# A change to a kernel

A Trainium2 kernel in raw Bass. Each change is traced through the code before it is run; then its result is given, and at the end why.

## The inputs

From the reference program:

~~~python
D_MODEL = 2048
BATCH = 1
SEQ = 256
DEPTH = 2
CHUNK = 64
EPS = 1e-6
D_MIX = D_MODEL
D_LRU = D_MIX // 2
LRU_BLOCKS = 16
LRU_BLOCK = D_LRU // LRU_BLOCKS
CONV_WIDTH = 4
LRU_C = 8.0
HEAD_DIM = 64
N_Q_HEADS = (D_MIX - D_LRU) // HEAD_DIM
N_KV_HEADS = 2
Q_PER_KV = N_Q_HEADS // N_KV_HEADS
Q_DIM = N_Q_HEADS * HEAD_DIM
KV_DIM = N_KV_HEADS * HEAD_DIM
IN_COLS = 2 * D_LRU + Q_DIM + 2 * KV_DIM
WINDOW = 128
WINDOW_CHUNKS = WINDOW // CHUNK
S5_GROUP = 16
S5_GROUPS = D_MODEL // S5_GROUP
S5_STATE = 64
D_FF = 4 * D_MODEL
N_EVEN = (DEPTH + 1) // 2
N_ODD = DEPTH // 2
NEG_INF = -1e30
kernel_name = "hybrid_rglru_swa_sink_s5_trunk"
~~~

The reference program's inputs, by name, type and shape:

~~~text
x: float32 [1, 256, 2048]
mix_norm_e: float32 [1, 2048]
w_in_e: float32 [1, 2048, 3328]
conv_w: float32 [1, 4, 1024]
conv_b: float32 [1, 1024]
lru_wa: float32 [1, 16, 64, 64]
lru_ba: float32 [1, 1024]
lru_wx: float32 [1, 16, 64, 64]
lru_bx: float32 [1, 1024]
lru_lambda: float32 [1, 1024]
q_gain: float32 [1, 64]
k_gain: float32 [1, 64]
sinks: float32 [1, 16]
w_out_e: float32 [1, 2048, 2048]
mix_norm_o: float32 [1, 2048]
s5_lam_re: float32 [1, 128, 64]
s5_lam_im: float32 [1, 128, 64]
s5_log_step: float32 [1, 128]
s5_b_re: float32 [1, 128, 64, 16]
s5_b_im: float32 [1, 128, 64, 16]
s5_c_re: float32 [1, 128, 16, 64]
s5_c_im: float32 [1, 128, 16, 64]
s5_d: float32 [1, 2048]
w_glu: float32 [1, 2048, 4096]
ffn_norm: float32 [2, 2048]
w_up: float32 [2, 2048, 8192]
w_down: float32 [2, 8192, 2048]
~~~

## The kernel

This version passes the check below. Parts that the changes do not touch are left out, as marked.

~~~python
from contextlib import ExitStack, contextmanager
import math
import concourse.bass as bass
from concourse import mybir
F32 = mybir.dt.float32
F32R = mybir.dt.float32r
ACT = mybir.ActivationFunctionType
ALU = mybir.AluOpType
AX = mybir.AxisListType
P = 128
D = 2048
L = 256
KC = D // P
EPS = 1e-6
DL = D // 2
LC = DL // P
NKV = 2
NH = 2 * LC + NKV
HD = 64
CH = 64
NCH = L // CH
QKV0 = 2 * DL
LRU_C = 8.0
FF = 4 * D
QTR = FF // D
UK = 4
NU = KC // UK
TW = 2 * P
NT = 64
TPC = 4
SH = 16
CT = 4
NC4 = L // CT
NSLOT = 6
S_IN, S_OUT, S_DIR, S_COS, S_SIN, S_ALL = 0, 512, 1024, 1280, 1536, 2048
TWO_PI_INV = 1.0 / (2.0 * math.pi)
MAGIC = 1.5 * 2.0 ** 23
PI_HI = 6.28125
PI_MID = 0.0019350051879882812
# ... lines 40 to 45 stand in the diff
P_GT = P_XB + 4
P_OUT = P_GT + 4
P_MLP0 = P_OUT + 8
P_GLU = P_MLP0 + 16 * QTR
P_MLP1 = P_GLU + 16
SLOT_SUM, SLOT_WIDE, SLOT_Q = 1, 4, 5
ATT0 = 6
GATE0 = ATT0 + 2 * LC
G_MIX0, G_MIX1, G_FF0, G_FF1, C_D, C_CW, C_CB = 0, 16, 32, 48, 64, 80, 112
N_PCOL = 120
C_BA, C_BX, C_LAM, C_QG, C_KG = 0, 8, 16, 24, 25
N_PCOL2 = 26
N_PAR = 20
class Tally:
    def __init__(self, sem, value=0):
        self.sem, self.start, self.count, self.seen = sem, value, 0, 0
    @property
    def value(self):
        return self.start + self.count
    def skip(self, n):
        self.count += n
        self.seen += n
    def inc(self, ins):
        ins.then_inc(self.sem, 1)
        self.skip(1)
    def wait(self, eng, n=1):
        self.skip(n)
        eng.wait_ge(self.sem, self.value)
    def again(self, eng):
        eng.wait_ge(self.sem, self.value)
@contextmanager
def trips(eng, n, *per_trip):
    entry = [t.value for t, _ in per_trip]
    seen = [t.seen for t, _ in per_trip]
    with eng.Fori(0, n) as i:
        for (t, k), at in zip(per_trip, entry):
            t.start, t.count = at + i * k, 0
        yield i
        for (t, k), was in zip(per_trip, seen):
            assert t.seen - was == k, (t.sem, t.seen - was, k)
    for (t, k), at, was in zip(per_trip, entry, seen):
        t.start, t.count, t.seen = at + n * k, 0, was + n * k
def trunk_kernel(nc, x, mix_norm_e, w_in_e, conv_w, conv_b, lru_wa, lru_ba, lru_wx, lru_bx, lru_lambda,
                 q_gain, k_gain, sinks, w_out_e, mix_norm_o, s5_lam_re, s5_lam_im, s5_log_step,
                 s5_b_re, s5_b_im, s5_c_re, s5_c_im, s5_d, w_glu, ffn_norm, w_up, w_down, out):
    w_in, w_out, w_gl = w_in_e[0], w_out_e[0], w_glu[0]
    ctx = ExitStack()
    with ctx:
        def sb(name, shape, dt=F32, on=ctx):
            return on.enter_context(nc.sbuf_tensor(name, shape, dt))
        def sem(name):
            return ctx.enter_context(nc.semaphore(name))
        par_d = nc.dram_tensor("s5_params", (KC, P, S_ALL), F32, kind="Internal").ap()
        u_d = nc.dram_tensor("s5_u", (KC, P, L), F32, kind="Internal").ap()
        y_d = nc.dram_tensor("s5_y_d", (KC, P, L), F32, kind="Internal").ap()
        xT = sb("xT", [P, KC, L])
        with ExitStack() as o:
            slot = sb("slot", [P, 4, S_ALL], on=o)
        A1 = sb("A1", [P, KC, 2 * L], F32R)
        with ExitStack() as o:
            xc = sb("xc", [P, LC, L], on=o)
            lr = sb("lr", [P, LC, L], on=o)
            s5w = sb("s5w", [P, 20, NT], on=o)
            prow = sb("prow", [N_PCOL, P], on=o)
            prow2 = sb("prow2", [N_PCOL2, P], on=o)
            lrow = sb("lrow", [P, P], on=o)
            srow = sb("srow", [1, 2 * NT + 2 * LC], on=o)
        A2 = sb("A2", [P, KC, 2 * L], F32R)
        raw = sb("raw", [P, NU, UK, TW])
        Wh = sb("Wh", [P, NU, UK, TW], F32R)
        Wl = sb("Wl", [P, NU, UK, TW], F32R)
        with ExitStack() as o:
            xin = sb("xin", [P, 2, D], on=o)
        with ExitStack() as o:
            bc = sb("bc", [P, 2, 2, KC * HD], on=o)
            lamp = sb("lamp", [P, 2, NT, CT], on=o)
            ep = sb("ep", [P, 2, NT, CT], on=o)
            t4 = sb("t4", [P, 4, TPC, SH, CT], on=o)
# ... lines 124 to 127 left out
        with ExitStack() as o:
            us = sb("us", [P, KC, TPC, NC4], on=o)
            us2 = sb("us2", [P, 4, TPC, NC4], on=o)
            ab = sb("ab", [P, 2, 2, TPC, 2, NC4], on=o)
# ... lines 132 to 152 left out
        rsel = sb("rsel", [NP2, NH, HD], F32R)
# ... lines 154 to 166 left out
        with ExitStack() as o:
            cti = sb("cti", [P, 2, TPC, HD + 2 * SH], on=o)
# ... lines 169 to 185 left out
        ps = ctx.enter_context(nc.psum_tensor("ps", [P, 4, 512], F32))
        px = ctx.enter_context(nc.psum_tensor("px", [P, 4, 512], F32))
# ... lines 188 to 212 left out
        pair_read = sem("pair_read")
# ... lines 214 to 230 left out
        s5_small = sem("s5_small")
        s5_inverse = sem("s5_inverse")
        lru_sp = sem("lru_sp")
        xb_ready = sem("xb_ready")
        g_ready = sem("g_ready")
        conv_done = sem("conv_done")
        gates_mm = sem("gates_mm")
        gates_sg = sem("gates_sg")
        lru_u = sem("lru_u")
        lru_sq = sem("lru_sq")
        lru_a = sem("lru_a")
        lru_m2 = sem("lru_m2")
        lru_m = sem("lru_m")
        lru_h = sem("lru_h")
        lru_y = sem("lru_y")
        qk_sq = sem("qk_sq")
        qk_sum = sem("qk_sum")
        qk_var = sem("qk_var")
        qk_root = sem("qk_root")
        qk_norm = sem("qk_norm")
        qk_wide = sem("qk_wide")
        q_normed = sem("q_normed")
        kd_ready = sem("kd_ready")
        v_t = sem("v_t")
        v_ready = sem("v_ready")
        scored = sem("scored")
        maxed = sem("maxed")
        expd = sem("expd")
        probs = sem("probs")
        p_t = sem("p_t")
        p_copied = sem("p_copied")
        att_o = sem("att_o")
        d_zero = sem("d_zero")
        d_loaded = sem("d_loaded")
        ct_mm = sem("ct_mm")
        ct_ready = sem("ct_ready")
        bp_ready = sem("bp_ready")
        cti_ident = sem("cti_ident")
        win_ready = sem("win_ready")
        kd1_ready = sem("kd1_ready")
        k_mm = sem("k_mm")
        kx_ready = sem("kx_ready")
        wout_ready = sem("wout_ready")
        uc_ready = sem("uc_ready")
        pp_zero = sem("pp_zero")
        last_squares = sem("last_squares")
        rss_ready = sem("rss_ready")
        us_ready = sem("us_ready")
        s5_v = sem("s5_v")
        s5_rot = sem("s5_rot")
        s5_z = sem("s5_z")
        s5_rho = sem("s5_rho")
        s5_g = sem("s5_g")
        s5_p = sem("s5_p")
        s5_sum = sem("s5_sum")
        s5_y = sem("s5_y")
        s5_ge = sem("s5_ge")
        s5_hi = sem("s5_hi")
        zeroed = sem("zeroed")
        out_t = sem("out_t")
        out_c = sem("out_c")
        block = ctx.enter_context(nc.Block())
        braw = bc[:, 0].rearrange("p k (j h) -> p k j h", h=SH)
        craw = bc[:, 1].rearrange("p k (c n) -> p k c n", c=KC)
        kshift = bc.rearrange("p w k (c n) -> p (w k) c n", c=KC)
        kdir = stg.rearrange("p b (c n) -> p (b c) n", n=TPC * HD)
        identg = ident.rearrange("p (t g h) -> p g t h", t=TPC, g=2)
        W = [s5w[:, k, :] for k in range(20)]
        step, a, hb, tmp, s2, c2, ac, ea, th = W[:9]
        lre, lim = lcol[:, 0, :], lcol[:, 1, :]
        em1, mask, t1, t2_, sinb, cosb, X, Y = W[9:17]
        cr, ci, n2 = coef[:, 0, :], coef[:, 1, :], W[19]
        S = [ls[:, k, :] for k in range(6)]
        def steps_of(c):
            return slice(TPC * c, TPC * c + TPC)
        def win_bank():
            return px[:, 0:2, 0:4 * (HD + SH)].rearrange("p b (t n) -> p b t n", t=2)
        def ct_bank():
# ... lines 309 to 316 stand in the diff
            return px[:, 1, :].rearrange("p (t k n) -> p t k n", t=TPC, k=2)
        def g_bank():
            return px[:, 3, :].rearrange("p (t k n) -> p t k n", t=TPC, k=2)
        def glu_unit(u):
            s, h = divmod(u, 2)
            return s, (P_GLU + h) % 2
        def slot_of(c):
            n = c % NSLOT
            return slot[:, n, :] if n < 4 else slot_last[:, :] if n == 4 else slot_over_sums[:, :]
        def cos_of(c):
            return slot_of(c)[:, S_COS:S_SIN].rearrange("p (t n) -> p t n", t=TPC).unsqueeze(2)\
                .to_broadcast([P, TPC, 2, NC4])
        def sin_of(c):
            return slot_of(c)[:, S_SIN:S_ALL].rearrange("p (t k n) -> p t k n", t=TPC, k=2)
        root18 = pb[0:NH, 0].rearrange("p n q -> p (n q)")[:, 0:L]
        def out_unit(u):
            return (u // 2, 2 + u % 2) if u < 8 else (u % 4, (u - 8) // 4)
        def out_banks(p):
            b = 2 * ((P_OUT + p) % 2)
            return ps[:, b:b + 2, :] if p < 2 else px[:, 2 * (p - 2):2 * (p - 2) + 2, :]
        def squares_of(j, c):
            return pt[:, j % 2].rearrange("p n q -> p (n q)")[:, c * L:c * L + L]
        def wide_root(half):
            return px[:, half // 2, (half % 2) * L:(half % 2) * L + L]
        def out_before(j):
            return {6: range(5), 7: range(5, 6), 8: range(6, 8)}[j]
        def sum_bank(n):
            return px[:, 0 if n == 3 else 3, 0:L]
        def prepared_at(c):
            return 4 + 41 * c // 15
        def gain(col):
            return pcol[:, bass.ds(col, 1)]
        def double_pairs(eng, n_pairs, body, *per_pair, first=0, last=0):
            for j in range(first):
                body(j, j % 2)
            mid = (n_pairs - first - last) // 2
            if mid:
                with trips(eng, mid, *per_pair) as i:
                    body(i * 2 + first, 0)
                    body(i * 2 + (first + 1), 1)
            for j in range(n_pairs - last, n_pairs):
                body(j, j % 2)
        @block.sync
        def _(sp):
            def load_pair(g, wide, row0, col0, turn=0):
                for s in range(NU):
                    if not (isinstance(g, int) and g == 0):
                        sp.wait_ge(lo_split, (g - 1) * NU + (s + 1))
                    src = wide[bass.ds(row0 + (s + turn) % NU * UK * P, UK * P), bass.ds(col0, TW)]
                    sp.dma_start(raw[:, s], src.rearrange("(c p) n -> p c n", p=P)).then_inc(landed[s], 16)
            def load_mlp(g0, layer, quarters=QTR):
                with sp.Fori(0, quarters) as q:
                    with sp.Fori(0, 8) as j:
                        load_pair(q * 16 + j + g0, w_up[layer], 0, q * D + j * TW)
                    with sp.Fori(0, 8) as j:
                        load_pair(q * 16 + j + (g0 + 8), w_down[layer], q * D, j * TW)
            def load_x(b):
                sp.dma_start(xin[:, :, bass.ts(b, 512)], x[0].rearrange("(a p) d -> p a d", p=P)[:, :, bass.ts(b, 512)])\
                    .then_inc(x_loaded[b], 16)
            def load_first(u):
                s, h = divmod(u, 2)
                if u >= NU:
                    sp.wait_ge(lo_split, u - NU + 1)
                src = w_in[s * UK * P:(s + 1) * UK * P, QKV0 + h * TW:QKV0 + (h + 1) * TW]
                sp.dma_start(raw[:, u % NU], src.rearrange("(c p) n -> p c n", p=P)).then_inc(landed[u % NU], 16)
            load_x(0)
            load_first(0)
            load_x(1)
            load_first(1)
            load_first(2)
            load_x(2)
            load_first(3)
            load_x(3)
            for u in range(NU, 2 * NU):
                load_first(u)
            load_pair(P_Q + 2, w_in, 0, 2 * TW + QKV0)
            sp.wait_ge(zeroed, 1)
            for k, w in enumerate((lru_wa, lru_wx)):
# ... lines 395 to 415 left out
            def load_slot(c):
                if c >= NSLOT:
                    sp.wait_ge(s5_y, c - NSLOT + 1)
                sp.dma_start(slot_of(c), par_d[c]).then_inc(slot_loaded[c % NSLOT], 16)
# ... lines 420 to 424 left out
            def load_glu(u):
                s, h = divmod(u, 2)
                sp.wait_ge(lo_split, P_GLU * NU + u - NU + 1)
                src = w_gl[s * UK * P:(s + 1) * UK * P, h * D:h * D + TW]
                sp.dma_start(raw[:, u % NU], src.rearrange("(c p) n -> p c n", p=P)).then_inc(landed[u % NU], 16)
            def load_third(s):
                sp.wait_ge(lo_split, (P_GLU + 1) * NU + s + 1)
# ... lines 432 to 453 left out
            load_pair(P_GLU + 3, w_gl, 0, TW + D)
            with sp.Fori(2, 8) as j:
                for h in range(2):
                    load_pair(j * 2 + (h + P_GLU), w_gl, 0, j * TW + h * D)
# ... lines 458 to 465 left out
        def _(pe):
            mm = nc.tensor.matmul
            pe.wait_ge(consts, 1)
            pe.wait_ge(gain_loaded, 16)
            nc.tensor.transpose(px[:, 3, 0:KC], prow[0:KC, :], ident[0:KC, 0:KC]).then_inc(gain_t, 1)
            def channels_major(i):
# ... lines 472 to 475 left out
                for c in range(2):
                    for a in range(2):
                        last = nc.tensor.transpose(px[:, i % 3, c * L + a * P:c * L + a * P + P],
                                                   xin[:, a, bass.ts(2 * i + c, P)], ident[:, :])
                last.then_inc(xt_done, 1)
            def first_unit(u):
# ... lines 482 to 484 left out
                for t in range(2):
                    for c in range(UK):
                        k = s * UK + c
                        cols = slice(t * P, t * P + P)
                        wide = lambda: mm(ps[:, 2 * h + t, :], Wh[:, u % NU, c, cols], A1[:, k, :],
                                          start=(k == 0), stop=(k == KC - 1))
                        half = lambda: mm(ps[:, 2 * h + t, 0:L], Wl[:, u % NU, c, cols], A1[:, k, 0:L],
# ... lines 492 to 499 left out
            def pair(g, d, A, ready=None, base=0, per_unit=0, turn=0, beside=None, freed=None):
                b = 2 * d
                if freed is not None:
                    pe.wait_ge(pair_read, freed)
                elif not (isinstance(g, int) and g < 2):
                    pe.wait_ge(pair_read, g - 1)
                for s in range(NU):
# ... lines 507 to 509 left out
                    for t in range(2):
                        for c in range(UK):
# ... lines 512 to 514 left out
                            wide = lambda: mm(ps[:, b + t, :], Wh[:, s, c, cols], A[:, k, :],
                                              start=(n == 0), stop=(n == KC - 1))
                            half = lambda: mm(ps[:, b + t, 0:L], Wl[:, s, c, cols], A[:, k, 0:L],
# ... lines 518 to 527 left out
            def channel_sum(n):
                pe.wait_ge(squared, 8 * n - (n > 3))
                mm(sum_bank(n), ones[:, :], ss[:, 0], start=True, stop=False)
                mm(sum_bank(n), ones[:, :], ss[:, 1], start=False, stop=True).then_inc(rms_sum, 1)
# ... lines 532 to 535 left out
            def parameters():
                pe.wait_ge(gain_ready, 1)
                pe.wait_ge(par_loaded, 16 * N_PAR)
                row = px[:, 3]
# ... lines 540 to 544 left out
                for g in range(2):
                    mm(row[64 * g:64 * g + 64, 274:274 + NT], ones[0:1, 0:64], steps[:, g], start=True, stop=True)
                    last = mm(row[64 * g:64 * g + 64, 274 + NT:274 + NT + LC], ones[0:1, 0:64], snk[:, g],
# ... lines 548 to 565 left out
            for a in range(2):
                last = mm(sum_bank(1)[:, bass.ts(a, P)], ones[:, :], sq[:, a, 0:P], start=True, stop=True)
            last.then_inc(rms_sum, 1)
            def head_sums(j):
                pe.wait_ge(qk_sq, j + 1)
                for c in range(2 if j < 4 else 1):
                    i = 2 * j + c
                    last = mm(px[0:NH, 3, L:2 * L], hsel[:, 16 - 2 * i:16 - 2 * i + NH], squares_of(j, c),
# ... lines 574 to 581 left out
            def values():
                for w in range(3):
                    last = nc.tensor.transpose(px[:, 2, w * P:w * P + P], kvT[:, 1, w * CH:w * CH + P], ident[:, :])
                last.then_inc(v_t, 1)
            def widen(i, half):
                return mm(px[:, half // 2, (half % 2) * L:(half % 2) * L + L],
                          rsel[:, 2 * i:2 * i + 2, :].rearrange("p h n -> p (h n)"), root_parts[:, :],
                          start=True, stop=True)
            def scores(i):
# ... lines 591 to 595 left out
                for n in range(NCH):
                    for h in range(2):
# ... lines 598 to 600 left out
                        last = mm(px[half, i % 2, n * P:n * P + nk], qT[half, i, n * CH:n * CH + CH],
                                  kd[half, i // 4, k0:k0 + nk], start=True, stop=True)
                last.then_inc(scored, 1)
            def transpose_probs(i):
# ... lines 605 to 607 left out
                for n in range(NCH):
                    nk = P if n else CH
                    last = nc.tensor.transpose(px[0:nk, 2, n * P:n * P + P], pb[:, i % 2, n, 0:nk], ident[:, :])
                last.then_inc(p_t, 1)
            def weigh_values(i):
# ... lines 613 to 615 left out
                for n in range(NCH):
                    for h in range(2):
                        nk = P if n else CH
                        last = mm(px[64 * h:64 * h + 64, 3, n * CH:n * CH + CH],
# ... lines 620 to 622 left out
            def gates(c):
# ... lines 624 to 629 left out
                for k in range(2):
                    last = mm(px[:, c % 2, k * L:k * L + L], wax[:, k, c, :], xc[:, c, :], start=True, stop=True)
# ... lines 632 to 658 left out
            for u in range(4 * NU):
                p, s = out_unit(u)
                if u == 0:
                    pe.wait_ge(pair_read, P_OUT - 1)
                if u == 2:
                    pe.wait_ge(pair_read, P_OUT)
# ... lines 665 to 670 left out
                for t in range(2):
                    for c in range(UK):
                        k = s * UK + c
                        cols = slice(t * P, t * P + P)
                        start, stop = (s, c) == (2, 0), (s, c) == (1, UK - 1)
                        wide = lambda: mm(out_banks(p)[:, t, :], Wh[:, u % NU, c, cols], A2[:, k, :], start=start, stop=stop)
                        half = lambda: mm(out_banks(p)[:, t, 0:L], Wl[:, u % NU, c, cols], A2[:, k, 0:L],
                                          start=False, stop=False)
                        if stop:
                            half()
                            last = wide()
                        else:
                            wide()
                            last = half()
                last.then_inc(unit_done, 1)
            for j in range(4):
                pair(P_OUT + 4 + j, (P_OUT + j) % 2, A2, freed=P_OUT + 1 + j if j < 2 else None)
            def s5_c_columns(c):
                if c == 0:
                    pe.wait_ge(bc_loaded, 64)
                if c >= 1:
                    pe.wait_ge(ct_ready, c)
                for k in range(2):
                    for g in range(2):
                        last = mm(ct_bank()[64 * g:64 * g + 64, k, :], craw[:, k, c, :], identg[:, g], start=True, stop=True)
                last.then_inc(ct_mm, 1)
            def s5_rows_and_kernels(c):
                pe.wait_ge(bp_ready, c + 1)
                pe.wait_ge(ct_ready, c + 1)
                if c == 0:
                    pe.wait_ge(cti_ident, 2)
                if c >= 1:
                    pe.wait_ge(win_ready, c)
                    pe.wait_ge(kx_ready, c)
                for t in range(TPC):
                    for k in range(2):
                        for g in range(2):
                            own = slice(64 * g, 64 * g + 64)
                            n = k * (HD + SH)
                            last = mm(win_bank()[own, t // 2, t % 2, n:n + HD + SH],
                                      bp[own, c % 2, k, t].rearrange("p h j -> p (h j)"),
                                      cti[own, c % 2, t, k * SH:k * SH + HD + SH], start=True, stop=True)
                last.then_inc(k_mm, 1)
            def prepare(n):
                for c in range(KC):
                    if n == prepared_at(c):
                        s5_c_columns(c)
                    if n == prepared_at(c) + 1:
                        s5_rows_and_kernels(c)
            def mlp(g0, a1_at, a1_unit, a2_at, norm, last_hook=None, hook=None):
                def up(j, d, q=0, quarter0=True):
                    pair(q * 16 + j + g0, (g0 + d) % 2, A1, a1_ready, a1_at, a1_unit)
                    if quarter0 and isinstance(j, int) and j == 0:
                        channel_sum(norm)
                def down(j, d, q=0):
                    pair(q * 16 + j + (g0 + 8), (g0 + d) % 2, A2, a2_ready, q * 8 + a2_at, 2)
                if hook:
                    for q in range(QTR - 1):
                        for j in range(8):
                            up(j, j % 2, q, q == 0)
                            hook(q * 16 + j)
                        for j in range(8):
                            down(j, j % 2, q)
                            hook(q * 16 + 8 + j)
                else:
                    double_pairs(pe, 8, up, first=2)
                    double_pairs(pe, 8, down)
                    with pe.Fori(1, QTR - 1) as q:
                        double_pairs(pe, 8, lambda j, d: up(j, d, q, False))
                        double_pairs(pe, 8, lambda j, d: down(j, d, q))
                double_pairs(pe, 8, lambda j, d: up(j, d, QTR - 1, False))
                def last_down(j, d):
                    if last_hook and isinstance(j, int):
                        last_hook(j)
                    down(j, d, QTR - 1)
                double_pairs(pe, 8, last_down, last=2 if last_hook else 0)
            mlp(P_MLP0, 8, 2, 16, 2, hook=prepare)
# ... lines 748 to 761 stand in the diff
                pe.wait_ge(s5_sum, c + 1)
                if c >= 1:
                    pe.wait_ge(s5_ge, c)
                direct = slot_of(c)[:, S_DIR:S_COS].rearrange("p (t n) -> p t n", t=TPC)
                for t in range(TPC):
                    for g in range(2):
                        own = slice(64 * g, 64 * g + 64)
                        mm(y_bank()[own, t, :], direct[own, t], us2[own, c % 4, t, :], start=True, stop=False)
                    for k in range(2):
                        for g in range(2):
                            own = slice(64 * g, 64 * g + 64)
                            n = S_OUT + (2 * t + k) * HD
                            last = mm(y_bank()[own, t, :], slot_of(c)[own, n:n + HD], pp[own, c % 2, 0, t, k, 0:NC4],
                                      start=False, stop=(k == 1))
                last.then_inc(s5_y, 1)
            def position_sum(squares, first, last):
                for k in range(2):
                    for j in range(CT):
                        done = mm(sum_bank(3)[:, 0:NC4], comb[:, (CT - j) % CT:(CT - j) % CT + P], squares[:, k, j::CT],
                                  start=first and (k, j) == (0, 0), stop=last and (k, j) == (1, CT - 1))
                return done
            pe.wait_ge(squared, 23)
            position_sum(ss, True, False)
            pe.wait_ge(last_squares, 1)
            position_sum(cross[:, (P_GLU - 1) % 2], False, True).then_inc(rms_sum, 1)
            pe.wait_ge(rms_var, 3)
            def glu_piece(n):
                u, t = divmod(n, 2)
# ... lines 790 to 795 stand in the diff
                for c in range(UK):
                    k = s * UK + c
                    cols = slice(t * P, t * P + P)
                    wide = lambda: mm(ps[:, 2 * d + t, :], Wh[:, u % NU, c, cols], A2[:, k, :],
                                      start=(k == 0), stop=(k == KC - 1))
                    half = lambda: mm(ps[:, 2 * d + t, 0:L], Wl[:, u % NU, c, cols], A2[:, k, 0:L],
                                      start=False, stop=False)
                    if k == KC - 1:
                        half()
                        last = wide()
                    else:
                        wide()
                        last = half()
                if t == 1:
                    last.then_inc(unit_done, 1)
            s5_in(0)
            s5_in(1)
            for c in range(1, KC):
                if c + 1 < KC:
                    s5_in(c + 1)
                if c >= 2:
                    s5_out(c - 2)
                if c >= 10:
                    glu_piece(c - 10)
            s5_out(KC - 2)
            glu_piece(6)
            s5_out(KC - 1)
            for n in range(7, 4 * NU):
                glu_piece(n)
            phase(P_GLU + 2, 14, A2)
            def frames_major(i):
                pe.wait_ge(x_final, 73 + i)
                if i >= 2:
                    pe.wait_ge(out_c, i - 1)
                for a in range(2):
                    for c in range(2):
                        last = nc.tensor.transpose(px[:, i % 2, (2 * a + c) * P:(2 * a + c + 1) * P],
                                                   xT[:, 2 * i + c, a * P:a * P + P], ident[:, :])
                last.then_inc(out_t, 1)
            def finished(j):
                for i in out_before(j):
                    frames_major(i)
            mlp(P_MLP1, 16, 2, 64, 4, finished)
            finished(8)
        @block.scalar
        def _(act):
            fn = nc.scalar.activation
            act.dma_start(prow[0:KC, :], mix_norm_e[0].rearrange("(c p) -> c p", p=P)).then_inc(gain_loaded, 16)
            hi = Tally(op_hi)
            xf = Tally(x_final)
            hid = Tally(hid_ready)
            var = Tally(rms_var)
            root = Tally(rms_root)
            gate = Tally(gated)
            act.preload_act_table(ACT.Copy)
            def split(g, s):
                act.wait_ge(landed[s], (g + 1) * 16)
                if not (isinstance(g, int) and g == 0):
                    act.wait_ge(unit_done, (g - 1) * NU + (s + 1))
                fn(Wh[:, s], raw[:, s], ACT.Copy).then_inc(hi_split, 1)
            def cross_terms(d, banks=None):
                banks = ps[:, 2 * d:2 * d + 2, :] if banks is None else banks
                fn(cross[:, d], banks[:, :, L:2 * L], ACT.Copy).then_inc(crossed, 1)
            def pair(g, d, nxt=True, before=None, beside=None, late=0):
                if nxt:
                    for s in range(NU - late):
                        split(g + 1, s)
                        if beside:
                            beside(s)
                if before:
                    before()
                act.wait_ge(unit_done, (g + 1) * NU)
                cross_terms(d)
                for s in range(NU - late, NU):
                    split(g + 1, s)
            def rms():
                act.preload_act_table(ACT.Sqrt)
                var.wait(act)
# ... lines 874 to 881 left out
            for i in range(KC // 2):
                act.wait_ge(xt_done, i + 1)
                src = px[:, i % 3, :].rearrange("p (c t) -> p c t", c=2)
# ... lines 885 to 915 left out
            def softmax_exp(i):
# ... lines 917 to 920 left out
                for n in range(NCH):
                    nk = P if n else CH
                    fn(pb[:, d, n, 0:nk], px[:, d, n * P:n * P + nk], ACT.Exp, bias=am[:, d, 1, n:n + 1],
                       scale=HD ** -0.5, accum_out=am[:, d, 2, n:n + 1])
                fn(am[:, d, 3, :], am[:, d, 1, :], ACT.Exp, bias=scol[:, NT + i:NT + i + 1]).then_inc(expd, 1)
            def copy_probs(i):
                d = i % 2
                act.wait_ge(p_t, i + 1)
                fn(pt[0:64, d, 0, :], px[0:64, 2, 0:P], ACT.Copy)
                fn(pt[:, d, 1:NCH, :], px[:, 2, P:NCH * P].rearrange("p (n q) -> p n q", n=NCH - 1), ACT.Copy)\
                    .then_inc(p_copied, 1)
            def attended(i):
# ... lines 933 to 935 left out
                hi.inc(fn(A2[:, LC + i, 0:L], px[:, 3, 0:L], ACT.Copy))
# ... lines 937 to 939 left out
            def gates(c):
                act.wait_ge(gates_mm, c + 1)
                fn(lr[:, c], px[:, c % 2, 0:L], ACT.Sigmoid, bias=pcol2[:, C_BA + c:C_BA + c + 1])
                fn(li[:, c], px[:, c % 2, L:2 * L], ACT.Sigmoid, bias=pcol2[:, C_BX + c:C_BX + c + 1])\
# ... lines 944 to 1009 left out
            def store_frames(j):
                for i in out_before(j):
                    act.wait_ge(out_t, i + 1)
                    fn(xin.rearrange("p a (i d) -> p a i d", i=8)[:, :, i, :],
                       px[:, i % 2, :].rearrange("p (a d) -> p a d", a=2), ACT.Copy).then_inc(out_c, 1)
# ... lines 1015 to 1056 left out
            def s5_b_rows(c):
# ... lines 1058 to 1060 left out
                fn(stg[:, c % 2, S_IN:S_OUT].rearrange("p (b t n) -> p b t n", b=2, t=2),
                   win_bank()[:, :, :, SH:SH + 2 * HD], ACT.Copy).then_inc(win_ready, 1)
# ... lines 1063 to 1106 left out
            for c in range(KC):
# ... lines 1108 to 1112 left out
                if c in (10, 12, 14):
                    split(P_GLU + 1, (c - 10) // 2)
            s5_high(KC - 3)
            split(P_GLU + 1, 3)
# ... lines 1117 to 1119 left out
            def glu_gate(j, c):
                act.wait_ge(pair_read, j + (P_GLU + 1))
# ... lines 1122 to 1127 left out
            def glu(j, d):
                c = (P_GLU + d) % 2
                pair(j + P_GLU, c)
                if d == 1:
                    glu_gate(j, c)
            split(P_GLU + 2, 0)
            split(P_GLU + 2, 1)
            act.wait_ge(unit_done, (P_GLU + 2) * NU - 1)
            cross_terms(P_GLU % 2)
            split(P_GLU + 2, 2)
            act.wait_ge(unit_done, (P_GLU + 2) * NU)
            cross_terms((P_GLU + 1) % 2)
            split(P_GLU + 2, 3)
            glu_gate(1, (P_GLU + 1) % 2)
# ... lines 1142 to 1146 left out
        def _(dve):
# ... lines 1148 to 1159 left out
            def parameters():
                dve.wait_ge(par_t, 1)
                row = px[:, 3]
# ... lines 1163 to 1172 left out
            nc.vector.tensor_copy(pcol[:, 0:KC], px[:, 3, 0:KC]).then_inc(gain_ready, 1)
            dve.wait_ge(gain_ready, 1)
            for i in range(KC // 2):
                hi.wait(dve)
                dve.wait_ge(x_copied, i + 1)
                src = px[:, i % 3, :].rearrange("p (c t) -> p c t", c=2)
# ... lines 1179 to 1210 left out
            def evict(g, d, dest=None, banks=None):
                dve.wait_ge(crossed, g + 1)
                banks = ps[:, 2 * d:2 * d + 2, :] if banks is None else banks
                tt(cross[:, d] if dest is None else dest, banks[:, :, 0:L], cross[:, d], ALU.add).then_inc(pair_read, 1)
                dve.wait_ge(pair_read, g + 1)
# ... lines 1216 to 1287 left out
            def softmax_max(i):
                d = i % 2
                dve.wait_ge(scored, i + 1)
                s = px[:, d, :].rearrange("p (n k) -> p n k", n=NCH)
                nc.vector.reduce_max(am[:, d, 0, 0:1], s[:, 0, 0:CH], AX.X)
                link(nc.vector.reduce_max(am[:, d, 0, 1:NCH], s[:, 1:NCH], AX.X))
                link(ts(am[:, d, 0, :], am[:, d, 0, :], HD ** -0.5, scol[:, NT + i:NT + i + 1], ALU.mult, ALU.max))
# ... lines 1295 to 1303 left out
            def attended(i):
                hi.wait(dve)
                tt(A2[:, LC + i, L:2 * L], px[:, 3, 0:L], A2[:, LC + i, 0:L].bitcast(F32), ALU.subtract)\
# ... lines 1307 to 1309 left out
            def beside(n):
                if n == SLOT_SUM:
                    dve.wait_ge(qk_sum, 5)
                    ts(nv[0:NH, :], px[0:NH, 3, L:2 * L], 1.0 / HD, EPS, ALU.mult, ALU.add).then_inc(qk_var, 1)
                    dve.wait_ge(v_t, 1)
                    nc.vector.tensor_copy(vw[:, :, :], px[:, 2, 0:3 * P].rearrange("p (w n) -> p w n", w=3))\
# ... lines 1316 to 1386 left out
            lru_input(0)
            out_split(6)
            lru_scan(0)
            out_split(7)
            lru_gated(0)
            lru_low(0)
            out_split(8)
            lru_input(1)
            out_split(9)
            lru_scan(1)
            out_split(10)
            lru_gated(1)
            lru_low(1)
            for u in range(11, 16):
                out_split(u)
            for p in range(4):
                out_split(16 + p)
                c = (P_OUT + p) % 2
                evict(P_OUT + p, c, banks=out_banks(p))
                residual(p, c)
                if p >= 1:
                    operand_from_x(p * 2 - 2, G_FF0)
            operand_from_x(6, G_FF0)
            def out_pair(j, d):
                c = (P_OUT + d) % 2
                pair(j + (P_OUT + 4), c)
                residual(j + 4, c)
                operand_from_x(j * 2 + 8, G_FF0)
            double_pairs(dve, 4, out_pair, (hi, 2))
            def mlp(g0, final, hook=None):
                def up(j, d, q=0, quarter0=True, beside=None):
                    c = (g0 + d) % 2
                    pair(q * 16 + j + g0, c, beside=beside,
                         before=rms if quarter0 and isinstance(j, int) and j == 0 else None)
                    link(tt(cross[:, c], cross[:, c], rs2, ALU.mult))
                    stt(cross[:, c], cross[:, c], 0.0, cross[:, c], ALU.max, ALU.mult).then_inc(hid_ready, 1)
                    hi.wait(dve)
                    k = bass.ds(j * 2, 2)
                    tt(A2[:, k, L:2 * L], cross[:, c], A2[:, k, 0:L].bitcast(F32), ALU.subtract).then_inc(a2_ready, 1)
                def down(j, d, q=0, nxt=True, beside=None, late=0):
                    c = (g0 + d) % 2
                    pair(q * 16 + j + (g0 + 8), c, nxt=nxt, beside=beside, late=late)
                    residual(j, c)
                    if late:
                        dve.wait_ge(x_final, 8 * QTR + 8)
                        xs = xT[:, 2 * j:2 * j + 2, :]
                        tt(cross[:, c], xs, xs, ALU.mult).then_inc(last_squares, 1)
                        split(q * 16 + j + (g0 + 9), NU - 1)
                if hook:
                    for q in range(QTR - 1):
                        for j in range(8):
                            up(j, j % 2, q, q == 0, beside=lambda s: hook(q * 16 + j, s))
                        for j in range(8):
                            down(j, j % 2, q, beside=lambda s: hook(q * 16 + 8 + j, s))
                else:
                    double_pairs(dve, 8, up, (hi, 2), (seq, 2), first=2)
                    double_pairs(dve, 8, down)
                    with trips(dve, QTR - 2, (hi, 8), (seq, 8)) as q:
                        double_pairs(dve, 8, lambda j, d: up(j, d, q + 1, False), (hi, 2), (seq, 2))
                        double_pairs(dve, 8, lambda j, d: down(j, d, q + 1))
                double_pairs(dve, 8, lambda j, d: up(j, d, QTR - 1, False), (hi, 2), (seq, 2))
                double_pairs(dve, 8, lambda j, d: down(j, d, QTR - 1, nxt=not (final and isinstance(j, int) and j == 7),
                                                       late=1 if not final and isinstance(j, int) and j == 7 else 0), last=2)
            def prepare(n, s):
                for c in range(KC):
                    if n == prepared_at(c) + 2 and s == 2:
                        dve.wait_ge(win_ready, c + 1)
                        dve.wait_ge(kd1_ready, c + 1)
                        to = kx[:, c].rearrange("p (b t h) -> p b t h", b=2, t=2)
                        diagonal = kd1[:, c % 2].rearrange("p (b t) h -> p b t h", b=2)
                        link(tt(to, win_bank()[:, :, :, 0:SH], diagonal, ALU.add))
                        tt(to, win_bank()[:, :, :, SH + 2 * HD:2 * SH + 2 * HD], to, ALU.add).then_inc(kx_ready, 1)
            mlp(P_MLP0, False, prepare)
            sums.wait(dve)
            ts(nv[:, 0:NC4], sum_bank(3)[:, 0:NC4], 1.0 / D, EPS, ALU.mult, ALU.add).then_inc(rms_var, 1)
            root.wait(dve)
            inv_root(nv[:, 0:NC4], rss[:, :], nw[:, 0:NC4], done=rss_ready)
            def s5_rotate(c):
# ... lines 1465 to 1472 stand in the diff
                if c >= 1:
                    dve.wait_ge(s5_p, c)
                nc.vector.tensor_tensor_scan(px[:, 3, :], px[:, 1, :], zb[:, c % 2].rearrange("p t k n -> p (t k n)"),
                                             0.0, ALU.mult, ALU.add).then_inc(s5_g, 1)
                dve.wait_ge(s5_g, c + 1)
                if c >= 2:
                    dve.wait_ge(s5_y, c - 1)
                tt(pp[:, c % 2, 0, :, :, 1:NC4 + 1], g_bank(), cos_of(c), ALU.mult)
                tt(pp[:, c % 2, 1, :, :, 1:NC4 + 1], g_bank(), sin_of(c), ALU.mult).then_inc(s5_p, 1)
            s5_rotate(0)
            dve.wait_ge(pp_zero, 1)
            for c in range(KC):
                if c + 1 < KC:
                    s5_rotate(c + 1)
                s5_scan(c)
            for s in range(NU):
                split(P_GLU + 1, s)
            def glu_gate(j, c):
                gate.wait(dve)
                link(tt(cross[:, c], cross[:, c], cross[:, 1 - c], ALU.mult))
                xs = xT[:, bass.ds(j - 1, 2), :].rearrange("p c (n i) -> p c i n", i=CT)
                tt(xs, xs, cross[:, c].rearrange("p c (i n) -> p c i n", i=CT), ALU.add).then_inc(x_final, 1)
                operand_from_x(j - 1, G_FF1)
            def glu(j, d):
                c = (P_GLU + d) % 2
                pair(j + P_GLU, c)
                if d == 1:
                    glu_gate(j, c)
            split(P_GLU + 2, 0)
            split(P_GLU + 2, 1)
            evict(P_GLU, P_GLU % 2)
            split(P_GLU + 2, 2)
            evict(P_GLU + 1, (P_GLU + 1) % 2)
            split(P_GLU + 2, 3)
            glu_gate(1, (P_GLU + 1) % 2)
            with trips(dve, 7, (hi, 1), (seq, 1), (gate, 1)) as i:
                glu(i * 2 + 2, 0)
                glu(i * 2 + 3, 1)
            mlp(P_MLP1, True)
        @block.gpsimd
        def _(pool):
            tt = nc.gpsimd.tensor_tensor
            seq = Tally(pool_seq)
            xf = Tally(x_final)
            def link(ins):
                seq.inc(ins)
                seq.again(pool)
            link(nc.gpsimd.memset(ident[:, :], 0.0))
            link(nc.gpsimd.memset(ones[:, :], 1.0))
            link(nc.gpsimd.memset(comb[:, :], 0.0))
            link(nc.gpsimd.memset(comb[:, 0::CT], 1.0))
            link(nc.gpsimd.memset(hsel[:, :], 0.0))
            link(nc.gpsimd.memset(hsel[0:64, 16:17], 1.0))
            link(nc.gpsimd.memset(hsel[64:P, 17:18], 1.0))
            nc.gpsimd.affine_select(out=ident[:, :], in_=ident[:, :], compare_op=ALU.not_equal, fill=1.0, base=0,
                                    pattern=[[-1, P]], channel_multiplier=1).then_inc(consts, 1)
            pool.wait_ge(consts, 1)
            def rows(col, src, n):
                pool.dma_start(prow[col:col + n, :], src.rearrange("(c p) -> c p", p=P)).then_inc(par_loaded, 16)
            def rows2(col, src, n):
                pool.dma_start(prow2[col:col + n, :], src.rearrange("(c p) -> c p", p=P)).then_inc(par_loaded, 16)
            rows(G_MIX1, mix_norm_o[0], KC)
            rows(G_FF0, ffn_norm[0], KC)
            rows(G_FF1, ffn_norm[1], KC)
            rows(C_D, s5_d[0], KC)
            for k in range(4):
                rows(C_CW + k * LC, conv_w[0, k], LC)
            rows(C_CB, conv_b[0], LC)
            rows2(C_BA, lru_ba[0], LC)
            rows2(C_BX, lru_bx[0], LC)
            rows2(C_LAM, lru_lambda[0], LC)
            for col, src in ((C_QG, q_gain), (C_KG, k_gain)):
                for h in range(2):
                    pool.dma_start(prow2[col:col + 1, h * HD:h * HD + HD], src).then_inc(par_loaded, 16)
            pool.dma_start(lrow[0:NT, :], s5_lam_re[0].rearrange("(j g) p -> j (g p)", g=2)).then_inc(par_loaded, 16)
            pool.dma_start(lrow[NT:P, :], s5_lam_im[0].rearrange("(j g) p -> j (g p)", g=2)).then_inc(par_loaded, 16)
            pool.dma_start(srow[0:1, 0:2 * NT], s5_log_step).then_inc(par_loaded, 16)
            pool.dma_start(srow[0:1, 2 * NT:], sinks).then_inc(par_loaded, 16)
            nc.gpsimd.memset(wax[:, :, :, :], 0.0).then_inc(zeroed, 1)
            link(nc.gpsimd.tensor_copy(rsel[:, :, :], ident[0:NP2, 0:NH].unsqueeze(2).to_broadcast([NP2, NH, HD])))
            link(nc.gpsimd.tensor_copy(root_parts[:, :], ident[0:NP2, P - 1:P].to_broadcast([NP2, L])))
            nc.gpsimd.tensor_copy(rsel[32:NP2], ident[32:NP2, 32:NP2].unsqueeze(2).to_broadcast([NH, NH, HD]))\
# ... lines 1555 to 1748 left out
            for g in range(2):
                own = slice(64 * g, 64 * g + 64)
                nc.gpsimd.tensor_copy(cti[own, :, :, SH:SH + HD].rearrange("p b t n -> p (b t) n"),
                                      ident[own, own].unsqueeze(1).to_broadcast([64, 2 * TPC, HD])).then_inc(cti_ident, 1)
# ... lines 1753 to 1797 left out
            def s5_input(c):
# ... lines 1799 to 1802 left out
                tt(us2[:, c % 4], us[:, c], rss[:, :].unsqueeze(1).to_broadcast([P, TPC, NC4]), ALU.mult).then_inc(us_ready, 1)
            def s5_turned(c):
                pool.wait_ge(s5_rot, c + 1)
                if c >= 2:
                    pool.wait_ge(s5_g, c - 1)
                tt(zb[:, c % 2], ab[:, c % 2, 0], ab[:, c % 2, 1, :, ::-1, :], ALU.subtract).then_inc(s5_z, 1)
# ... lines 1809 to 1852 left out
~~~

## The check

Each version is built for the chip and then run in the instruction-level simulator with its race detector on. The run must end, and the outputs must be finite and agree with the reference within bounds. A version can fail by a data race, a semaphore race, a deadlock, NaN or inf, wrong values, a read of memory that it has not written, or a refusal by the build. The simulator fills memory that was never written with NaN and refuses most reads of bytes that still belong to an earlier tile.

## Change 1, to the kernel above

~~~diff
--- before.py
+++ after.py
@@ -40,6 +40,7 @@
 PI_LO = 2.0 * math.pi - PI_HI - PI_MID
 PI_CLAMP = 3.1415925
 NP2 = 32 + NH
+V_ALONE = 13
 P_Q = 0
 P_KV = P_Q + 4
 P_XB = P_KV + 1
@@ -309,8 +310,9 @@
             return px[:, 2, 0:2 * HD].rearrange("p (k n) -> p k n", k=2)
         def ct_of(c, k):
             return cti[:, c % 2, :, k * (HD + SH):k * (HD + SH) + SH]
-        def v_bank():
-            return px[:, 0, :].rearrange("p (t k n) -> p t k n", t=TPC, k=2)
+        def v_bank(c):
+            bank = ps[:, 3] if c % 2 and c < V_ALONE else px[:, 0]
+            return bank.rearrange("p (t k n) -> p t k n", t=TPC, k=2)
         def y_bank():
             return px[:, 2, 0:L].rearrange("p (t n) -> p t n", t=TPC)
         def rho_bank():
@@ -748,14 +750,18 @@
             def s5_in(c):
                 pe.wait_ge(us_ready, c + 1)
                 pe.wait_ge(slot_loaded[c % NSLOT], 16 * (c // NSLOT + 1))
-                if c >= 1:
+                if c == 1:
+                    pe.wait_ge(pair_read, P_GLU)
+                if 2 <= c < V_ALONE:
+                    pe.wait_ge(s5_rot, c - 1)
+                if c >= V_ALONE:
                     pe.wait_ge(s5_rot, c)
                 for t in range(TPC):
                     for k in range(2):
                         for g in range(2):
                             own = slice(64 * g, 64 * g + 64)
                             n = S_IN + (2 * t + k) * HD
-                            last = mm(v_bank()[own, t, k, :], slot_of(c)[own, n:n + HD], us2[own, c % 4, t, :],
+                            last = mm(v_bank(c)[own, t, k, :], slot_of(c)[own, n:n + HD], us2[own, c % 4, t, :],
                                       start=True, stop=True)
                 last.then_inc(s5_v, 1)
             def s5_out(c):
@@ -790,6 +796,8 @@
                 s, d = glu_unit(u)
                 if n == 0:
                     pe.wait_ge(pair_read, P_GLU)
+                if n == 3:
+                    pe.wait_ge(s5_rot, V_ALONE - 1)
                 if t == 0:
                     pe.wait_ge(lo_split, P_GLU * NU + u + 1)
                     pe.wait_ge(a2_ready, 48 + UK * (s + 1))
@@ -1465,8 +1473,8 @@
                 dve.wait_ge(s5_v, c + 1)
                 if c >= 2:
                     dve.wait_ge(s5_z, c - 1)
-                tt(ab[:, c % 2, 0], v_bank(), cos_of(c), ALU.mult)
-                tt(ab[:, c % 2, 1], v_bank(), sin_of(c), ALU.mult).then_inc(s5_rot, 1)
+                tt(ab[:, c % 2, 0], v_bank(c), cos_of(c), ALU.mult)
+                tt(ab[:, c % 2, 1], v_bank(c), sin_of(c), ALU.mult).then_inc(s5_rot, 1)
             def s5_scan(c):
                 dve.wait_ge(s5_z, c + 1)
                 dve.wait_ge(s5_rho, c + 1)
~~~

### Trace

1. The hunks, in order.
- Hunk 1 adds the constant `V_ALONE = 13`.
- Hunk 2 makes `v_bank(c)` return `ps[:, 3]` for odd c below 13 and `px[:, 0]` otherwise.
- Hunk 3 changes the waits of `s5_in`: c = 1 waits for `pair_read` P_GLU, c = 2..12 for `s5_rot` c-1, c >= 13 for `s5_rot` c. The matmul output becomes `v_bank(c)`.
- Hunk 4 adds to `glu_piece`, at n == 3, a wait for `s5_rot` 12.
- Hunk 5 makes the two reads in `s5_rotate` use `v_bank(c)`.

2. Constants. P_KV = 4, P_XB = 5, P_GT = 9, P_OUT = 13, P_MLP0 = 21, P_GLU = 21 + 64 = 85, P_MLP1 = 101. P_GLU is odd. `ps` has four banks of 512 fp32. The new view of `ps[:, 3]` has 512 columns, split as t = 4, k = 2, n = 64, the same as `px[:, 0]`. It fills exactly one 2 KiB bank. TensorE may write it and VectorE may read it; each `tt` takes one PSUM input, with `cos_of` or `sin_of` in SBUF. Shapes and operands are legal.

3. Is `ps[:, 3]` free when `s5_in(1)` first writes it? The last MLP0 pairs are 83 and 84. With g0 = 21, j = 7 gives d = (21+1)%2 = 0, so pair 84 uses banks 0 and 1, and pair 83 uses banks 2 and 3. `pe.wait_ge(pair_read, P_GLU)` asks for 85 evictions, and `evict(84)` supplies the 85th. The VectorE evictions are sequential, and each waits for `crossed`, so ScalarE's reads through `cross_terms` are also finished. The first write is ordered.

4. Can that wait hang? VectorE finishes MLP0 and its `late` square before `s5_rotate(0)`, and the eviction needs nothing from `s5_in`. PE has already waited for `rms_var` 3 by then. No cycle appears.

5. Reuse among the V products. c = 2 writes `px[:, 0]`, last used by c = 0, and waits for `s5_rot` 1, which rotation 0 supplies. c = 3 writes `ps[:, 3]`, last used by c = 1, and waits for 2. c = 11 waits for 10, covering rotation 9. c = 12 writes `px[:, 0]` and waits for 11, covering rotation 10. c = 13 also writes `px[:, 0]`, used just before by c = 12, and waits for 13, covering rotation 12. c = 14 and c = 15 wait for 14 and 15. All of these reuses are ordered. Each matmul here is a single start/stop group, so no partial sum is lost between them.

6. The other tenant of `ps[:, 3]` is the GLU. `s, d = glu_unit(u)` gives d = (85 + h) % 2, so h = 0 gives d = 1 and h = 1 gives d = 0. The output is `ps[:, 2 * d + t, :]`.
- n = 0: u = 0, t = 0, bank 2.
- n = 1: u = 0, t = 1, bank 3.
- n = 2: u = 1, t = 0, bank 0.
- n = 3: u = 1, t = 1, bank 1.
- n = 4 and 5: banks 2 and 3 again.
So bank 3 is first entered by piece 1, while the added wait stands before piece 3, which writes bank 1.

7. When does piece 1 run? The PE loop calls `glu_piece(c - 10)` for c >= 10. At c = 10: `s5_in(11)` writes `ps[:, 3]`, then come `s5_out(8)` and piece 0. At c = 11: `s5_in(12)`, `s5_out(9)`, then piece 1, which writes all 512 columns of `ps[:, 3]`. At c = 12: `s5_in(13)`, `s5_out(10)` and piece 2.

8. Is rotation 11, the last reader of V in `ps[:, 3]`, ordered before piece 1? It is finished at `s5_rot` = 12. On PE before piece 1 the strongest printed `s5_rot` wait is that of `s5_in(12)`, for 11. This stops at rotation 10. The old code waited there for 12. Piece 1 has t = 1, so the `if t == 0` waits for `lo_split` and `a2_ready` do not apply, and the new n == 3 wait comes two trips later.

9. Could another wait give the order indirectly? Piece 0 waits for `pair_read` 85, `lo_split` 341 and `a2_ready` 52. The first belongs to MLP0, the third to early S5 columns. `s5_out(9)` waits for `s5_sum` 10 and `s5_ge` 9. On VectorE the order is rotate(10), scan(9), rotate(11), scan(10). Thus the products for column 9, which s5_sum 10 presumably follows, are issued before rotation 11. `s5_ge` 9 concerns column 8. Neither needs rotation 11 by the printed lines. `us_ready` 13 and `s5_sum` come from Pool lines whose calling order is left out; an order through `s5_turned(11)` in front of `s5_input(12)` or the column 9 sum cannot be seen, and none is assumed.

10. What happens in the overlap? PE program order keeps piece 1 after the V matmuls of column 11, but VectorE reads V(11) twice in `s5_rotate(11)`, from `ps[:, 3]`. PE writes the same bank and all the same columns with `start=(k == 0)`. The Trainium skill's PSUM page says that TensorE writing and VectorE reading one bank and quadrant at once is a collision, and that engines need semaphores by bank and quadrant. If the write came first in full, rotation 11 would take GLU sums instead of V. The two accesses have no printed ordering.

11. Does the misplaced wait add a hang? At n = 3 the loop is at c = 13 and `s5_in(14)` has already waited for 14, so `s5_rot` 12 has passed and the wait holds nothing back. The counter `s5_rot` only rises by one per rotation on one engine, so its waits are monotone and unambiguous.

12. Remaining neighbours. `us2[:, c % 4]` and the slots keep their old waits; running one column further ahead on PE only reads data guarded by `us_ready` and `slot_loaded`. `ab[:, c % 2]` is still protected by the `s5_z` wait in rotate. `g_bank` in px 3, `y_bank` in px 2 and the rho bank are not moved.

13. Forecast. The startup, the two-bank alternation and the return to one bank at 13 are ordered. The fault is piece 1 entering `ps[:, 3]` with only `s5_rot` 11 established while rotation 11 reads that bank. A race detector should report it before any comparison of values. The residual doubt is an unseen Pool order that could imply the missing edge.

Verdict before the run: it fails with a data race (chance of passing: 7 in 100).

### Result

The version failed with a data race.

~~~text
PsumBankConflict: PSUM bank conflict (core 0): PE WRITE(ps) and the earlier DVE READ(ps) both use PSUM bank 3, partitions 0-31, and nothing orders them: the earlier instruction is DVE instruction #882 and engine PE is only synchronized with DVE instructions through #880.
Prior Instruction I-13893 : DVE TensorTensor out=[dt.float32@ab_set+1536:[[2048, 128], [1, 512]]] in=[dt.float32@ps_set+1536:[[2048, 128], [1, 512]], dt.float32@slot_over_sums_set+1536:[[2048, 128], [1, 512]]] op=AluOpType.mult  update:S[s5_rot]++1
Current Instruction I-7409 :  PE Matmult out=[dt.float32@ps_set+1536:[[2048, 128], [1, 512]]] in=[dt.float32r@A2_set:[[8192, 128], [1, 512]], dt.float32r@Wh_set+128:[[4096, 128], [1, 128]]] start_tensor_calc=True stop_tensor_calc=False tile_size=(128, 128) tile_position=(0, 0) 
~~~

## Trying a fix

Step 8 found it: the DVE read #882, which raises `s5_rot`, is rotation 11's sine product, and the PE write is piece 1 entering bank 3. The added wait for 12 stands at `n == 3`, two pieces late; it must stand at `n == 1`.

~~~diff
--- before.py
+++ after.py
@@ -797,5 +797,5 @@
                 if n == 0:
                     pe.wait_ge(pair_read, P_GLU)
-                if n == 3:
+                if n == 1:
                     pe.wait_ge(s5_rot, V_ALONE - 1)
                 if t == 0:
~~~

At `n == 1` the count 12 covers both reads of rotation 11 before PE writes bank 3. Rotation 11 needs `s5_in(11)`, issued one trip earlier, and `s5_out(7)`, issued earlier still, so the wait closes no cycle. A later rotation's increment follows the counted ones on VectorE. The remaining risk is a left-out line that relied on the old `s5_rot` wait in later columns; it appears small. Chance of passing: 91 in 100.

The patched version passed the check.

The run confirms that one wait moved from `n == 3` to `n == 1` is enough for the check; the patched version was not run on a chip. The patch cures the fault and keeps the second bank. It orders piece 1 after rotation 11, as the kernel before the change did through the wait of `s5_in(12)` for 12. Setting `V_ALONE = 11`, which was not run, would also give the order by the printed lines: column 11 would return to `px[:, 0]`, and `s5_in(11)` and `s5_in(12)` would each wait for the rotation of the column just before.

## Why change 1 failed

The rule, from the message and the Trainium skill's PSUM page, is that two engines on one bank and quadrant must be ordered. Before the change V stayed in `px[:, 0]`, away from the GLU's banks, so no such order was needed. The skill page says such an overlap raises `PSUM_COLLISION` and spoils readers' data, so a run on the chip can end with that error and wrong values.

The trace in hindsight. The forecast was right, with the right cause, and steps 6 to 8 decided it. Step 9 left open whether unprinted Pool order might supply the edge; the message settles that, since PE's synchronization with DVE stops two instructions short of the read. Step 10's wrong V values were a possibility; no run shows them.

To carry over. When a buffer moves to a PSUM bank that a later phase also uses, compute which piece of that phase first enters that bank and check that a wait, direct or through other waits, orders the last accesses of the bank by other engines before that piece, especially where a per-trip wait was loosened.
